# A change to a kernel

A Trainium2 kernel in raw Bass. Each change is traced through the code before it is run; then its result is given, and at the end why.

## The inputs

From the reference program:

~~~python
D_MODEL = 2048
BATCH = 1
SEQ = 1024
DEPTH = 1
MIX_WIDTH = D_MODEL
HEAD_DIM = 64
BLOCK = 128
ROPE_THETA = 10000.0
EPS = 1e-6
NEG_INF = -1e30
A_WIDTH = MIX_WIDTH // 2
A_VDIM = 2 * HEAD_DIM
A_HEADS = A_WIDTH // A_VDIM
A_SUB = HEAD_DIM
B_WIDTH = MIX_WIDTH - A_WIDTH
B_HEADS = B_WIDTH // HEAD_DIM
B_KV_HEADS = B_HEADS // 8
B_GROUP = B_HEADS // B_KV_HEADS
WINDOW = 128
SPLIT_SIZES = (
    A_HEADS * 2 * A_SUB,
    A_HEADS * 2 * A_SUB,
    A_WIDTH,
    A_WIDTH,
    B_HEADS * HEAD_DIM,
    B_KV_HEADS * HEAD_DIM,
    B_KV_HEADS * HEAD_DIM,
    B_WIDTH,
)
PROJ_WIDTH = sum(SPLIT_SIZES)
SPLIT_IDX = tuple(int(i) for i in np.cumsum(SPLIT_SIZES)[:-1])
kernel_name = "hymba_diffattn_swa_sinks_layer"
_drawn_inputs = setup_inputs
def setup_inputs(seed: int = 0) -> dict:
    key = jax.random.key(seed)
    ks = jax.random.split(key, 16)
    f32 = jnp.float32
    x = jax.random.normal(ks[0], (BATCH, SEQ, D_MODEL), f32)
    positions = jnp.broadcast_to(jnp.arange(SEQ, dtype=jnp.int32), (BATCH, SEQ))
    gain = lambda k, shape: 1.0 + 0.05 * jax.random.normal(k, shape, f32)
    return {
        "x": x,
        "positions": positions,
        "norm_w": gain(ks[1], (DEPTH, D_MODEL)),
        "w_in": jax.random.normal(ks[2], (DEPTH, D_MODEL, PROJ_WIDTH), f32) * D_MODEL ** -0.5,
        "q_norm_a": gain(ks[3], (DEPTH, A_SUB)),
        "k_norm_a": gain(ks[4], (DEPTH, A_SUB)),
        "lambda_q1": 0.1 * jax.random.normal(ks[5], (DEPTH, A_SUB), f32),
        "lambda_k1": 0.1 * jax.random.normal(ks[6], (DEPTH, A_SUB), f32),
        "lambda_q2": 0.1 * jax.random.normal(ks[7], (DEPTH, A_SUB), f32),
        "lambda_k2": 0.1 * jax.random.normal(ks[8], (DEPTH, A_SUB), f32),
        "subln_w": gain(ks[9], (DEPTH, A_VDIM)),
        "q_norm_b": gain(ks[10], (DEPTH, HEAD_DIM)),
        "k_norm_b": gain(ks[11], (DEPTH, HEAD_DIM)),
        "sinks": 0.5 * jax.random.normal(ks[12], (DEPTH, B_HEADS), f32),
        "w_out": jax.random.normal(ks[13], (DEPTH, MIX_WIDTH, D_MODEL), f32) * MIX_WIDTH ** -0.5,
    }
def setup_inputs(seed=0):
    import zlib
    import numpy as np
    out = dict(_drawn_inputs(seed))
    spreads = {}
    factors = {'q_norm_a': 2.742,
     'k_norm_a': 3.454,
     'lambda_q1': 200.0,
     'lambda_q2': 2.994,
     'lambda_k2': 4.603,
     'subln_w': 3.179,
     'q_norm_b': 8.0,
     'k_norm_b': 8.0,
     'sinks': 200.0}
    for name, (base, spread) in spreads.items():
        noise = np.random.default_rng([zlib.crc32(name.encode()), seed]).standard_normal(out[name].shape)
        drawn = base * np.exp(spread * noise) if base else spread * noise
        out[name] = __import__('jax').numpy.asarray(drawn.astype(out[name].dtype))
    for name, factor in factors.items():
        out[name] = (out[name] * factor).astype(out[name].dtype)
    return out
~~~

## The kernel

This version passes the check below. Parts that the changes do not touch are left out, as marked.

~~~python
import math
from contextlib import ExitStack
import concourse.bass as bass
import numpy as np
from concourse import mybir
F32 = mybir.dt.float32
F32R = mybir.dt.float32r
I32 = mybir.dt.int32
ALU = mybir.AluOpType
ACT = mybir.ActivationFunctionType
AX = mybir.AxisListType.X
P = 128
D = 2048
S = 1024
# ... lines 15 to 18 left out
AH = 8
BC = 4
# ... lines 21 to 29 left out
NQ_IN = 4 * (2 + 4 * (AH + BC))
N_AT_A = [1, 1, 1, 1, 2, 2, 2, 2]
KINDS = "A" * AH + "B" * BC
# ... lines 33 to 40 left out
OUT_TILES = [(g, kk) for g in range(len(GROUPS)) for kk in range(HALF_K)]
STORED = [g for g, (x, n) in enumerate(GROUPS) if x in OUT_OF]
NQ_OUT = NQ_IN + 8
RING_LOADS = {3: (4, 5), 6: (6, 7)}
RING_SPLITS = {0: (3,), 6: (4, 5), 8: (6, 7), 14: (8, 9)}
# ... lines 46 to 90 left out
    cur, prev, nxt = kind(first_it), kind(first_it - 1), kind(first_it + 1)
# ... lines 92 to 115 left out
    for it in range(-1, 13):
# ... lines 117 to 148 left out
def decoder_layer(nc, x, positions, norm_w, w_in, q_norm_a, k_norm_a, lambda_q1, lambda_k1,
# ... lines 150 to 163 left out
    with ExitStack() as ctx:
        def sb(name, shape, dt=F32):
            return ctx.enter_context(nc.sbuf_tensor(name, shape, dt))
        def sem(name):
            return ctx.enter_context(nc.semaphore(name))
# ... lines 169 to 184 left out
        with nc.sbuf_tensor("w_kv_lo", [P, 4, 512], F32R) as w_kv_lo:
            pass
        expd = sb("expd", [P, 2, S])
# ... lines 188 to 192 left out
        tbuf = sb("w_out_sums", [P, 4, 512])
        o_sb = sb("o_sb", [P, 256])
# ... lines 195 to 217 left out
        x_buf = [expd[:, :, :].rearrange("p a b -> p (a b)"), stage_rows[:, :]]
        ps_a = ctx.enter_context(nc.psum_tensor("ps_a", [P, 4, 512], F32))
        ps_b = ctx.enter_context(nc.psum_tensor("ps_b", [P, 4, 512], F32))
        p_proj = [ps_a[:, 0, :], ps_a[:, 1, :]]
        p_s = ps_a[:, 2:4, :]
# ... lines 223 to 226 left out
        def kv_sums(b):
            return ps_a[:, 2 * b:2 * b + 2, :].rearrange("p a (r c) -> p (a r) c", r=2)
        kv_raw = [a.rearrange("p a b -> p (a b)") for a in (w_raw[:, :, :], gate_y[:, :, :])]
        kv_raw += [stage_rows[:, 0:1024], stage_rows[:, 1024:2048]]
        def kv_part(Q):
            return kv_raw[Q // 2][:, (Q % 2) * 512:(Q % 2) * 512 + 512]
        def kv_weights(a, a_kv, Q):
            return a[:, Q, :] if Q < 4 else a_kv[:, Q - 4, :]
        names = """consts k_zeros ident_ready par_in lam_in lam_sum lam_exp pos_in ang rope_arg rope_ready
            x_sq x_pow x_scaled x_hi norm_in ones_ready norm_spread norm_copied kv_summed kv_read kv_lo_pool
            w_hi_ready w_lo_ready w_used
            tp_done tp_free sq_ready ss_ready norm_chain rs_ready
            t_hi v_hi_ready v_split s_done masked max_ready x_done sink_ready sink_exp
# ... lines 240 to 244 left out
        sm = {n: sem("s_" + n) for n in names}
# ... lines 246 to 301 left out
        def _(sp):
# ... lines 303 to 315 left out
            def load_ring(R):
                Q, n, kk = NQ_IN + R, R // 4, R % 4
                wait(sp, sm["w_lo_ready"], Q - 1)
                sp.dma_start(w_raw[:, Q % 2, :], w_out[0, kk * P:(kk + 1) * P, n * 512:(n + 1) * 512])\
                  .then_inc(w_in_sem[Q % 2], 16)
            def load_held(n):
                if n:
                    sp.wait_ge(sm["p1_summed"], 2)
                else:
                    sp.wait_ge(sm["w_used"], NQ_IN)
# ... lines 326 to 330 left out
            def load_w_out(j):
# ... lines 332 to 334 left out
                (x, n), Q = GROUPS[g], NQ_OUT + j
# ... lines 336 to 343 left out
                wait(sp, sm["w_lo_ready"], Q - 1)
                sp.dma_start(w_raw[:, Q % 2, :], src).then_inc(w_in_sem[Q % 2], 16)
# ... lines 346 to 349 left out
            def load_left(x, pair):
# ... lines 351 to 359 left out
                else:
                    sp.wait_ge(sm["w_used"], NQ_IN - 4 + (LEFT_AT[x][0] + hi - 1) // 4 + 1)
# ... lines 362 to 371 left out
            def load_row(k):
# ... lines 373 to 378 left out
                sp.dma_start(tbuf[:, c:c + 2, :].rearrange("p a t -> p (a t)"), scr_y[k * P:(k + 1) * P, :])\
                  .then_inc(y_row_in[k % 2], 16)
            def store_s3(k):
                sp.wait_ge(sm["s3_sum"], k + 1)
                sp.dma_start(scr_s[3, k * P:(k + 1) * P, :], tbuf[:, k % 2 * 2, :]).then_inc(sm["s3_stored"], 16)
            def load_rows(kk, b):
# ... lines 385 to 388 left out
                sp.dma_start(tbuf[:, 2 * b:2 * b + 2, :].rearrange("p a t -> p (a t)"), scr_y[r:r + P, :])\
                  .then_inc(sm["y_rows_in"], 16)
            def store_s(kk):
                sp.wait_ge(sm["s_sum"], 3 * kk + 3)
                sp.dma_start(scr_s[0:3, kk * P:(kk + 1) * P, :].rearrange("m r t -> r m t"), tbuf[:, 0:3, :])\
                  .then_inc(sm["s_stored"], 16)
            def load_blocks(it, h, blocks):
                wait(sp, sm["t_stored"], it * 128 + 64 * h)
                c = h * 512
                for m in blocks:
                    r0, c0 = ((0, 0), (0, 1024), (1024, 1024), (1024, 0))[m]
                    sp.dma_start(tbuf[:, m, :], w_out[0, bass.ds(it * P + r0, P), c0 + c:c0 + c + 512])\
                      .then_inc(sm["t_in"], 16)
            def store_sums(it, h, blocks):
                sp.wait_ge(sm["t_done"], it * 8 + (4 * h + 4))
                for m in blocks:
                    sp.dma_start(scr_t[m, bass.ds(it * P, P), h * 512:(h + 1) * 512], tbuf[:, m, :])\
# ... lines 406 to 410 left out
            def load_ahead(it, first, s):
                if first == len(KINDS) - 1:
                    if s in HELD_LOADS:
                        load_held(HELD_LOADS[s])
                    for R in RING_LOADS.get(s, ()):
                        load_ring(R)
# ... lines 417 to 546 left out
            def body(it, first):
                for s in range(16):
# ... lines 549 to 564 left out
                    back1 = step_at(i - 1, it, first)
                    back2 = step_at(i - 2, it, first)
                    if s % 2 == 0:
# ... lines 568 to 573 left out
                        if back1:
                            load_gate(back1)
# ... lines 576 to 631 left out
                x, n = GROUPS[STORED[e]]
                h, c = OUT_OF[x]
                c = 1024 * c + n * 512
                return a[h * 512:(h + 1) * 512, c:c + 512].rearrange("(r p) c -> p r c", r=4)
            def res_half(e, h):
                return x_buf[e % 2].rearrange("p (r c) -> p r c", r=4)[:, 2 * h:2 * h + 2, :]
            def load_res(e, h):
                if e >= 2:
                    sp.wait_ge(out_st[e % 2], 32 * (e // 2))
                sp.dma_start(res_half(e, h), part(x2, e)[:, 2 * h:2 * h + 2, :]).then_inc(res_in[e % 2], 16)
            def store_out(e, h):
                sp.wait_ge(sm["out_ready"], 4 * (STORED[e] - 2) + 2 * h + 2)
                sp.dma_start(part(out2, e)[:, 2 * h:2 * h + 2, :], res_half(e, h)).then_inc(out_st[e % 2], 16)
            iterations(sp, body, SP_PHASES)
            for j in range(16, len(OUT_TILES)):
                load_w_out(j + 4)
                if j in (16, 25):
                    store_s(6 if j == 16 else 7)
                if j in (18, 19):
                    load_rows(7, j - 18)
                if j in (21, 22):
                    load_p1(1, j - 21)
                if j in LEFT_LOADS:
                    load_left(*LEFT_LOADS[j])
                for e, at in RES_LOADS.items():
                    if j in at:
                        load_res(e, at.index(j))
                for e, g in enumerate(STORED[:-1]):
                    f = 8 * (g + 1) + (5 if e < 2 else 4)
                    if j in (f, f + 1):
                        store_out(e, j - f)
            e = len(STORED) - 1
            for r in range(4):
                sp.wait_ge(sm["out_ready"], 4 * (len(GROUPS) - 3) + r + 1)
                sp.dma_start(part(out2, e)[:, r], x_buf[e % 2][:, r * 512:(r + 1) * 512]).then_inc(out_st[e % 2], 16)
            for b in range(2):
                sp.wait_ge(out_st[b], 32 * (len(STORED) // 2) + (32 if b else 0))
                sp.wait_ge(gstored[b], 16 * (AH + 2 * BC))
                sp.wait_ge(ystored[b], 8 * NR * (AH + 2 * BC))
        @block.scalar
        def _(act):
            def split_w(Q, b4, w=512):
                wait(act, w_in_sem[b4 % 2], (Q - b4) * 8 + (16 * (b4 // 2 + 1) - 64))
                wait(act, sm["w_used"], Q - 7 if isinstance(Q, int) and Q < 12 else Q - 3)
                act.activation(w_hi[:, b4, 0:w], w_raw[:, b4 % 2, 0:w], ACT.Copy).then_inc(sm["w_hi_ready"], 1)
            def split_kv(Q):
                act.wait_ge(w_kv_in[Q // 2], 16)
                act.activation(kv_weights(w_hi, w_kv_hi, Q), kv_part(Q), ACT.Copy).then_inc(sm["w_hi_ready"], 1)
            def square_x(r):
                act.wait_ge(x_in[r % 3], 16 * (r // 3 + 1))
                act.activation(hT_lo[:, :, r * P:(r + 1) * P], x_raw[r % 3].rearrange("p (k t) -> p k t", k=KT),
                               ACT.Square, accum_out=ss_x[:, r:r + 1]).then_inc(sm["x_sq"], 1)
            def kv_out(b):
                wait(act, sm["w_used" if b else "kv_summed"], 8 if b else 1)
                if b:
                    wait(act, sm["ss_ready"], b)
                act.activation(gate_y[:, 0, :].rearrange("p (r c) -> p r c", r=4), kv_sums(b)[:, :, 0:P], ACT.Square)\
# ... lines 689 to 699 stand in the diff
                    act.wait_ge(sm["tp_done"], 4 * r + g + 1)
                    act.activation(hT_hi[:, 4 * g:4 * g + 4, r * P:(r + 1) * P],
                                   ps_b[:, g, :].rearrange("p (k t) -> p k t", k=4), ACT.Copy)\
                       .then_inc(sm["x_hi"], 1)
                if r + 2 < NR:
                    square_x(r + 2)
                if r == 6:
                    act.wait_ge(sm["rope_arg"], 2)
                    act.activation(cos_t[:, :, :], cos_t[:, :, :], ACT.Sin).then_inc(sm["rope_ready"], 1)
                    act.activation(sin_t[:, :, :], sin_t[:, :, :], ACT.Sin).then_inc(sm["rope_ready"], 1)
            kv_out(0)
            act.wait_ge(sm["lam_sum"], 1)
            act.activation(neg_lam[:, 2:4], neg_lam[:, 0:2], ACT.Exp).then_inc(sm["lam_exp"], 1)
            for Q in range(8, 10):
                split_w(Q, Q % 4)
            kv_out(1)
            def stage_free(before, b, it, first):
                if before is KV_TILES[1]:
                    wait(act, stored[b], 32)
                elif before["kind"] == "O":
                    wait(act, stored[b], (before["T"] + 1) * 16)
                elif before["turned"]:
                    n = use_number(("PT", before["p"], b), it, first)
                    wait(act, sm["tp_free"], n + 1)
                else:
                    wait(act, gstored[b], before["GT"] * 16 + 16)
            def evacuate(d, before, u, it, first):
                for b in range(2):
                    if b and d["kind"] == "O":
                        act.wait_ge(sm["p1_summed"], d["p"] + 1)
                    else:
                        wait(act, sm["w_used" if b else "pp_done"], u * 4 + 4 if b else u - 1)
                    stage_free(before, b, it, first)
                    if d["turned"] or d["kind"] == "O":
                        act.activation(stage[:, b, :], p_proj[b], ACT.Copy).then_inc(pp_copied[b], 1)
                    else:
                        act.activation(stage[:, b, :], p_proj[b], ACT.Tanh, scale=0.5).then_inc(pp_tanh[b], 1)
            def mask_high():
                act.wait_ge(sm["consts"], 8)
                act.wait_ge(sm["ident_ready"], 2)
                act.wait_ge(sm["pv_done"], AH * NR)
                for h in range(2):
                    act.activation(mask_r[:, h * 256:(h + 1) * 256], mask[:, :], ACT.Copy)
                act.activation(ident_r, ident[:, :], ACT.Copy).then_inc(sm["mask_high"], 1)
# ... lines 744 to 753 left out
            def body(it, first):
                Q0 = (it + 1) * 16 + 8
                for s in range(16):
                    i = s // 2
                    d, u, before = proj_tile(it, first, s)
                    last = first == len(KINDS) - 1
                    if last:
                        for R in RING_SPLITS.get(s, ()):
                            split_w(NQ_IN + R, R % 4)
                        for g in HELD_SPLITS.get(s, ()):
                            held_high(g)
                    elif d:
                        split_w(Q0 + (s + 2), (s + 2) % 4)
                    t = y_time(first, s)
                    a11_high(*{14: (0, 1), 16: (4, 5), 18: (6, 7)}.get(t, ()))
                    for k in S3_HIGHS.get(s, ()) if last else ():
                        high_of("S3", k)
                    if d:
                        if s % 4 == 3 and not last:
                            evacuate(d, before, u, it, first)
                    elif s < 4:
                        for j in range(4 * s + 2, 4 * s + 6):
                            if j == 8:
                                second_b(step_at(i - 1, it, first))
                            split_w(NQ_OUT + j, j % 4)
# ... lines 779 to 782 left out
                    back1 = step_at(i - 1, it, first)
# ... lines 784 to 787 left out
                    if s % 2 == 0:
                        if back2 and back2["k"] == "A":
                            wait(act, sm["o_pow"], back2["G"] * 4 + 4)
                            act.activation(o_sb[:, 0:P], o_sb[:, 0:P], ACT.Copy, scale=ss_o[:, 0:1])\
                               .then_inc(sm["o_ready"], 1)
                        if back1:
                            wait(act, sm["pv_done"], back1["G"])
                            for m, (lo, hi) in enumerate(at_spans(back1)):
                                name = ("AT", back1["i"], m)
# ... lines 797 to 799 left out
                        for g in HELD_SPLITS_LATE.get(s, ()) if last else ():
                            held_high(g)
                        if s == 14 and last:
# ... lines 803 to 805 left out
                        elif cur and (not last or s == 14):
                            exp_b(cur, it - AH)
                    else:
                        if cur and cur["k"] == "A":
                            exp_a(cur, 1)
                        if back1 and back1["k"] == "A":
                            wait(act, sm["pv_done"], back1["G"] + 1)
                            act.activation(o_sb[:, P:2 * P], p_o[:, P:2 * P], ACT.Copy).then_inc(sm["o_second"], 1)
                        elif back1 and d and not last:
                            second_b(back1)
# ... lines 816 to 822 left out
                        if last and s < 15:
                            hi_v(cur, it)
                        if last and s % 4 == 3 and s < 15:
                            evacuate(d, before, u, it, first)
                        if last and s < 15:
                            exp_b(cur, it - AH)
                        if back1 and last:
                            second_b(back1)
                        if back1 and back1["k"] == "A":
                            wait(act, sm["o_read"], back1["G"] * 2 + 2)
                            act.activation(p_o[:, 2 * P:3 * P], o_sb[:, 0:P], ACT.Square,
                                           scale=inv_sum[:, back1["i"] % 2, 0:1], accum_out=ss_o[:, 2:3])\
                               .then_inc(sm["o_squared"], 1)
                        if cur:
                            if not last or s == 15:
                                hi_v(cur, it)
                        if t == 15:
                            split_w(NQ_IN + 2, 2)
# ... lines 841 to 848 left out
            def out_work(j):
                for x, kk in split_at(j):
                    high_of(x, kk)
                for g in range(2):
                    r = j - (8 * (g + 1) + 3)
                    if 0 <= r < 4:
                        act.wait_ge(sm["w_used"], NQ_OUT + HALF_K * (g + 1))
                        act.wait_ge(sm["o_read"], 2 * NR * len(KINDS))
                        act.activation(z_sum[g][:, r, :], (ps_a, ps_b)[g][:, r, :], ACT.Copy).then_inc(sm["p7_copied"], 1)
# ... lines 858 to 882 left out
            def exp_a(st, c):
# ... lines 884 to 888 left out
                act.activation(expd[:, c, 0:w], flat[:, 0:w], ACT.Exp, bias=neg_max[:, c:c + 1],
                               accum_out=sums[:, c:c + 1]).then_inc(sm["x_done"], 1)
            def exp_b(st, j):
# ... lines 892 to 895 left out
                for r in range(2):
                    for p in range(2):
                        n = 2 * r + p
                        ins = act.activation(expd[:, st["i"] % 2, n * 256 + lo:n * 256 + 256],
# ... lines 900 to 904 left out
            for j in range(18, len(OUT_TILES)):
                split_w(NQ_OUT + j, j % 4)
                out_work(j)
        @block.tensor
        def _(pe):
# ... lines 910 to 915 left out
            def quarter(d, u, q, b, before):
# ... lines 917 to 927 left out
                if part_o:
                    n, second = d["p"] // 2, d["p"] % 2
                    t = slice((2 * second + b) * P, (2 * second + b + 1) * P)
                    for kk in (2 * q, 2 * q + 1):
                        if kk < 4:
                            b_hi, b_lo = w_hi[:, kk, :], w_lo[:, kk, :]
                            if b == 0 and not second:
                                pe.wait_ge(sm["w_lo_ready"], NQ_IN + 4 * n + kk + 1)
# ... lines 936 to 977 left out
            def scores_b(st, it, first):
# ... lines 979 to 983 left out
                last = first == len(KINDS) - 1
                if last:
                    pe.wait_ge(sm["mask_high"], 1)
                for r in range(2):
                    if last:
                        pe.matmul(p_s[:, r, :], ident_r, mask_r, start=True, stop=False)
                    for p in range(2):
                        mm = q_times_k(p_s[:, r, p * 256 + lo:p * 256 + 256],
                                       q_pair[:, (2 * r + p) * P:(2 * r + p + 1) * P], k_dup[0][:, t], kT_lo[0][:, t],
                                       not last, not last or p == 1)
                    mm.then_inc(sm["s_done"], 1)
            def turn_probs(st, it, first):
                i = st["i"]
                if st["k"] == "A":
                    wait(pe, sm["comb_done"], st["G"] + 1)
                    blocks = [expd[:, 1, b * P:(b + 1) * P] for b in range(i + 1)]
                else:
                    wait(pe, sm["probs_scaled"], st["G"] - (AH * NR - 1))
                    blocks = [expd[:, i % 2, n * 256 + b * P:n * 256 + (b + 1) * P]
# ... lines 1003 to 1010 left out
            def values(st, it, first):
                i = st["i"]
                last = ("AT", i, len(at_spans(st)) - 1)
                wait(pe, sm["v_split"], v_count(st["k"], st["unit"], i))
                wait(pe, sm["tp_free"], use_number(last, it, first) + 1)
# ... lines 1016 to 1032 left out
            def turn_o(st, it, first):
# ... lines 1034 to 1036 left out
                pe.transpose(p_tr[bank_of(name, first)][:, 0:P], o_sb[:, 0:P], ident[:, :])\
# ... lines 1038 to 1060 left out
            def out_rows(j, r):
# ... lines 1062 to 1064 left out
                return three((ps_a, ps_b)[g % 2][:, r, :], operand(hT_hi, x, kk)[:, t], operand(hT_lo, x, kk)[:, t],
# ... lines 1066 to 1086 left out
            def body(it, first):
                for s in range(16):
# ... lines 1089 to 1091 left out
                    back1 = step_at(i - 1, it, first)
# ... lines 1093 to 1096 left out
                    elif s < 4:
                        if s == 0:
                            first_tiles()
                            out_tile(2)
                            turn_probs(back1, it, first)
                            out_tile(3)
                        elif s == 1:
                            out_tile(4)
                            values(back1, it, first)
# ... lines 1106 to 1118 left out
                    last = first == len(KINDS) - 1
                    if last and s % 2 and i + 1 < NR:
                        turn_qk(cur["k"], i + 1, it, first)
                    if d:
                        quarter(d, u, s % 4, 1, before)
                    if s % 2 == 0:
                        if cur and cur["k"] == "A":
                            scores_a(cur, 0, it, first)
                        elif cur:
                            scores_b(cur, it, first)
                        if back1:
                            turn_probs(back1, it, first)
                        continue
                    if tb:
                        turn_tile(tb[0], tb[2], use_number(tb[1], it, first), bank_of(tb[1], first))
                    if cur and cur["k"] == "A":
                        scores_a(cur, 1, it, first)
                    if back1:
                        values(back1, it, first)
                    nk = cur["k"] if cur and i + 1 < NR else kind(first + 1) if i + 1 == NR else None
                    if nk and not last:
                        turn_qk(nk, (i + 1) % NR, it, first)
            def turn_x(r):
                for g in range(4):
                    n = 4 * r + g
                    pe.wait_ge(sm["x_scaled"], n + 1)
                    wait(pe, sm["tp_free"], n - 3)
                    for k in range(4):
                        f = (4 * g + k) * P
                        mm = pe.transpose(ps_b[:, g, k * P:(k + 1) * P], x_raw[r % 3][:, f:f + P], ident[:, :])
                    mm.then_inc(sm["tp_done"], 1)
            def kv_rows(r, half):
                dst = ps_a[:, r // 2, (r % 2) * 256:(r % 2) * 256 + 256]
                t = slice(r * P, (r + 1) * P)
                for kk in range(half * HALF_K, (half + 1) * HALF_K):
                    Q, c = kk // 2, slice(kk % 2 * 256, kk % 2 * 256 + 256)
                    if kk % 4 == 0:
                        pe.wait_ge(sm["tp_free"], 4 * r + kk // 4 + 1)
                    if r == 0 and Q % 2:
                        pe.wait_ge(sm["kv_lo_pool"], Q // 2 + 1)
                    elif r == 0:
                        pe.wait_ge(sm["w_lo_ready"], Q + 2)
                    mm = three(dst, hT_hi[:, kk, t], hT_lo[:, kk, t], kv_weights(w_hi, w_kv_hi, Q)[:, c],
                               kv_weights(w_lo, w_kv_lo, Q)[:, c], kk == 0, kk == KT - 1)
                    if r == NR - 1 and kk % 2:
                        mm.then_inc(sm["w_used"], 1)
                if half and r == 3:
                    mm.then_inc(sm["kv_summed"], 1)
# ... lines 1167 to 1173 stand in the diff
            for r in range(NR):
                kv_rows(r, 0)
                if r + 1 < NR:
                    turn_x(r + 1)
                kv_rows(r, 1)
            pe.wait_ge(sm["k_zeros"], 2)
            iterations(pe, body)
            last = range(len(OUT_TILES) - 4, len(OUT_TILES))
            for j in range(16, last[0]):
                out_tile(j)
            for r in range(4):
                for j in last:
                    if r == 0:
                        pe.wait_ge(sm["w_lo_ready"], NQ_OUT + j + 1)
                        left_ready(j)
                    mm = out_rows(j, r)
                mm.then_inc(sm["row_summed"], 1)
        @block.vector
        def _(dve):
            links = [0]
            def link(ins):
                links[0] += 1
                ins.then_inc(sm["ang"], 1)
                dve.wait_ge(sm["ang"], links[0])
            def tt(o, a, b, op):
                return dve.tensor_tensor(o, a, b, op)
            def split_w(Q, b4, w=512):
                wait(dve, sm["w_hi_ready"], Q + 1)
                tt(w_lo[:, b4, 0:w], w_raw[:, b4 % 2, 0:w], w_hi[:, b4, 0:w].bitcast(F32), ALU.subtract)\
                    .then_inc(sm["w_lo_ready"], 1)
            def split_kv(Q):
                dve.wait_ge(sm["w_hi_ready"], Q + 1)
                tt(kv_weights(w_lo, w_kv_lo, Q), kv_part(Q), kv_weights(w_hi, w_kv_hi, Q).bitcast(F32), ALU.subtract)\
                    .then_inc(sm["w_lo_ready"], 2)
            def copy_norm(g):
                dve.wait_ge(sm["norm_spread"], g + 1)
                dve.tensor_copy(norm_rows[:, g * 512:(g + 1) * 512], ps_a[:, g, :]).then_inc(sm["norm_copied"], 1)
            def scale_x(r):
                dve.wait_ge(sm["x_pow"], 3 * (r + 1))
                for g in range(4):
                    if r == 0:
                        if g + 2 < 4:
                            copy_norm(g + 2)
                        dve.wait_ge(sm["norm_copied"], g + 1)
                    c = slice(g * 512, (g + 1) * 512)
# ... lines 1219 to 1235 left out
            turns = o_sb[:, :]
# ... lines 1237 to 1294 left out
            for Q in range(8, 10):
                split_w(Q, Q % 4)
# ... lines 1297 to 1300 left out
            def a11_low(*ks):
                for k in ks:
                    low_of("A11", k)
            def sum_blocks(it, h, m):
# ... lines 1305 to 1308 left out
                b11, b12, b22, b21 = (tbuf[:, j, :] for j in range(4))
# ... lines 1310 to 1327 left out
            def sum_group(g, r):
# ... lines 1329 to 1336 left out
                ps = (ps_a, ps_b)[g % 2][:, r, :]
# ... lines 1338 to 1381 left out
                x3 = dst.rearrange("p (g c) -> p g c", g=8)
                tt(x3, p_tr[bank].rearrange("p (g c) -> p g c", g=8),
                   head_w[:, d["w"], :].unsqueeze(1).to_broadcast([P, 8, HD]), ALU.mult)\
                    .then_inc(sm["tp_free"], 1)
            def rotate(d, b, n):
                if not d["norm"]:
                    return
                seq = d["K"] * 2 + b
                dst = rows[:, b, :]
                x5 = dst.rearrange("p (r h f c) -> p r h f c", r=4, h=2, f=2)
                tmp = gate_y[:, 1, :] if d is KV_TILES[0] else p_tmp
                t5 = tmp.rearrange("p (r h f c) -> p r h f c", r=4, h=2, f=2)
                r4 = slice(4 * b, 4 * b + 4)
                sn = sin_t[:, r4, :].unsqueeze(2).to_broadcast([P, 4, 2, HALF])
                cs = cos_t[:, r4, :].unsqueeze(2).to_broadcast([P, 4, 4, HALF])
                if d is KV_TILES[0]:
                    wait(dve, sm["kv_read"], b + 1)
                    wait(dve, sm["norm_chain"], 3 * b)
                else:
                    wait(dve, sm["tp_free"], n + 1)
                wait(dve, sm["ss_ready"], seq + 1)
                tt(t5[:, :, :, 0, :], x5[:, :, :, 1, :], sn, ALU.mult)
                tt(t5[:, :, :, 1, :], x5[:, :, :, 0, :], sn, ALU.mult).then_inc(sm["norm_chain"], 1)
                x4 = dst.rearrange("p (r g c) -> p r g c", r=4, g=4)
                wait(dve, sm["norm_chain"], seq * 3 + 1)
                tt(x4, x4, cs, ALU.mult).then_inc(sm["norm_chain"], 1)
                wait(dve, sm["norm_chain"], seq * 3 + 2)
                tt(x5[:, :, :, 0, :], x5[:, :, :, 0, :], t5[:, :, :, 0, :], ALU.subtract)
                tt(x5[:, :, :, 1, :], x5[:, :, :, 1, :], t5[:, :, :, 1, :], ALU.add)\
                    .then_inc(sm["norm_chain"], 1)
            def max_a(st, c):
                i = st["i"]
                flat = p_s.rearrange("p a b -> p (a b)")
                last = flat[:, i * P:(i + 1) * P]
                n = st["G"] * 2 + (c + 1)
                wait(dve, sm["s_done"], n)
                tt(last, last, mask[:, P:2 * P], ALU.add).then_inc(sm["masked"], 1)
                wait(dve, sm["masked"], n)
                dve.tensor_reduce(neg_max[:, c:c + 1], flat[:, 0:(i + 1) * P], AX, ALU.max, negate=True)\
                   .then_inc(sm["max_ready"], 1)
            def mask_b(st):
                lo = P if st["i"] == 0 else 0
                for r in range(2):
                    wait(dve, sm["s_done"], st["G"] * 2 + (r + 1))
# ... lines 1426 to 1432 stand in the diff
                    wait(dve, sm["masked"], st["G"] * 2 + 2)
                else:
                    wait(dve, sm["s_done"], st["G"] * 2 + 2)
                sk = sink_t[:, bass.ds(j * 4, 4)].rearrange("t (p r) -> t r p", r=2)
# ... lines 1437 to 1442 stand in the diff
                dve.tensor_scalar(neg_max[:, 0:4], neg_max[:, 4:8], -1.0, None, ALU.mult)\
                   .then_inc(sm["sink_ready"], 1)
                wait(dve, sm["sink_ready"], gb * 4 + 3)
                tt(high, low, sk, ALU.add).then_inc(sm["sink_ready"], 1)
            def held_low(g):
                dve.wait_ge(sm["p1w_hi"], g + 1)
                tt(held(hT_lo, g), held(hT_lo, g).bitcast(F32), held(hT_hi, g).bitcast(F32), ALU.subtract)\
                    .then_inc(sm["p1w_lo"], 1)
            def lo_probs(st, it, first):
                for m, (lo, hi) in enumerate(at_spans(st)):
                    name = ("AT", st["i"], m)
                    if st["k"] == "A":
                        seq = st["unit"] * 12 + sum(N_AT_A[:st["i"]]) + m
                    else:
                        seq = (st["unit"] - AH) * 16 + (12 * AH + 2 * st["i"] + m)
                    wait(dve, sm["at_hi"], seq + 1)
                    tt(aT_lo[:, lo:hi], p_tr[bank_of(name, first)][:, 0:hi - lo], aT_hi[:, lo:hi].bitcast(F32),
                       ALU.subtract).then_inc(sm["tp_free"], 1)
            def lo_qk(nk, i, it, first):
                name = ("T", i)
                bank = p_tr[bank_of(name, first)]
                w = P if nk == "A" else 2 * P
                unit = it + 1 if i == 0 else it
                wait(dve, sm["t_hi"], (unit * NR + i) * 2 + 2)
                t = slice(i * P, (i + 1) * P)
                for c, h in enumerate(half_rows):
                    col = slice(c * w, (c + 1) * w)
                    ins = dve.scalar_tensor_tensor(q_pair[half_rows[1 - c], col], bank[h, 0:w], QSCALE,
                                                   q_pair[h, col].bitcast(F32), ALU.mult, ALU.subtract)
                if not new_kv(nk, unit):
                    ins.then_inc(sm["tp_free"], 1)
                    return
                if nk == "A":
                    for c, h in enumerate(half_rows):
                        ins = tt(kT_lo[c][h, t], bank[h, w:w + P], k_dup[c][h, t].bitcast(F32), ALU.subtract)
                else:
                    ins = tt(kT_lo[0][:, t], bank[:, w:w + P], k_dup[0][:, t].bitcast(F32), ALU.subtract)
                ins.then_inc(sm["tp_free"], 1)
            def combine(st):
                inv = inv_sum[:, st["i"] % 2, :]
                wait(dve, sm["x_done"], st["G"] * 2 + 2)
                dve.reciprocal(inv[:, 0:2], sums[:, 0:2]).then_inc(sm["comb_chain"], 1)
                wait(dve, sm["comb_chain"], st["G"] * 2 + 1)
                dve.tensor_scalar(coef[:, :], sums[:, 0:1], neg_lam[:, 5:6], inv[:, 1:2], ALU.mult, ALU.mult)\
                   .then_inc(sm["comb_chain"], 1)
                wait(dve, sm["comb_chain"], st["G"] * 2 + 2)
                w = (st["i"] + 1) * P
                dve.scalar_tensor_tensor(expd[:, 1, 0:w], expd[:, 1, 0:w], coef[:, :], expd[:, 0, 0:w],
                                         ALU.mult, ALU.add).then_inc(sm["comb_done"], 1)
            def sum_b(st):
                gb = st["G"] - AH * NR
                wait(dve, sm["sink_exp"], gb + 1)
                tt(sums[:, :], sums[:, :], sink_e[:, :], ALU.add).then_inc(sm["b_sum"], 1)
                wait(dve, sm["b_sum"], gb * 2 + 1)
                dve.reciprocal(inv_sum[:, st["i"] % 2, :], sums[:, :]).then_inc(sm["b_sum"], 1)
            def y_out(st, it, first):
                i = st["i"]
                wait(dve, gate_ld[i % 2], stored_before(st) + (16 if st["k"] == "A" else 32))
                if st["k"] == "A":
                    name, w = ("YT", i), P
                    wait(dve, sm["tp_done"], use_number(name, it, first) + 1)
                    dve.scalar_tensor_tensor(gate_y[:, i % 2, 0:w], p_tr[bank_of(name, first)][:, 0:w], sub_c[:, 1:2],
                                             gate_y[:, i % 2, 0:w], ALU.mult, ALU.mult).then_inc(sm["tp_free"], 1)
                else:
                    wait(dve, sm["o_second"], st["G"] + 1)
                    tt(p_o[0:HD, :], p_o[0:HD, :], o_second_b.bitcast(F32), ALU.add).then_inc(sm["o_joined"], 1)
                    wait(dve, sm["o_joined"], st["G"] - (AH * NR - 1))
                    dve.scalar_tensor_tensor(gate_y[0:HD, i % 2, :], p_o[0:HD, :], 0.5, gate_y[0:HD, i % 2, :],
                                             ALU.mult, ALU.mult).then_inc(sm["o_read"], 2)
            dve.wait_ge(sm["consts"], 8)
            kv_heads(1)
            dve.wait_ge(sm["rope_ready"], 2)
            for b in range(2):
                rotate(KV_TILES[0], b, None)
            def body(it, first):
                Q0 = (it + 1) * 16 + 8
                for s in range(16):
                    i = s // 2
                    d, u, before = proj_tile(it, first, s)
                    t = y_time(first, s)
                    cur = step_at(i, it, first)
                    back1 = step_at(i - 1, it, first)
                    back2 = step_at(i - 2, it, first)
# ... lines 1526 to 1532 stand in the diff
                    elif d:
                        split_w(Q0 + (s + 2), (s + 2) % 4)
                    elif s < 4:
                        for j in range(4 * s + 2, 4 * s + 6):
                            if j == 8:
# ... lines 1538 to 1544 stand in the diff
                        gate(d, 0)
                        gate(d, 1)
                    if s % 2 and cur and cur["k"] == "B" and not last:
                        sum_b(cur)
                    tb = turned_before(it, first, s)
                    late = norm_block_back(it, first, s, 1)
                    if s % 2 and cur and cur["k"] == "A":
                        max_a(cur, 1)
                    if tb:
                        n = use_number(tb[1], it, first)
                        rows_out(tb[0], tb[2], n, bank_of(tb[1], first))
                    if s % 2 == 0:
                        if cur and cur["k"] == "A":
                            max_a(cur, 0)
# ... lines 1559 to 1569 stand in the diff
                            tt(o_sb[:, 0:P], p_o[:, 0:P], o_sb[:, P:2 * P], ALU.add).then_inc(sm["o_read"], 2)
                        if cur and cur["k"] == "A":
                            combine(cur)
                        if back1 and back1["k"] == "B" and d and not last:
                            y_out(back1, it, first)
                        nk = cur["k"] if cur and i + 1 < NR else kind(first + 1) if i + 1 == NR else None
                        if nk:
                            lo_qk(nk, (i + 1) % NR, it, first)
                        if last:
                            sum_b(cur)
                            y_out(back1, it, first)
                        if t == 15:
                            split_w(NQ_IN + 2, 2)
                            a11_low(2, 3)
                    if tb and not norm_block_back(it, first, s, 0):
                        rotate(tb[0], tb[2], n)
                    if late:
                        rotate(late[0], 1, use_number(late[1], it, first))
                    if cur and cur["k"] == "A" and 2 <= s % 8 < 6:
                        sum_blocks(it, s // 8, s % 8 - 2)
            iterations(dve, body)
            for j in range(18, len(OUT_TILES)):
                split_w(NQ_OUT + j, j % 4)
                out_work(j)
            for r in range(4):
                add_before(len(STORED) - 1, r)
            for r in range(4):
                sum_group(len(GROUPS) - 1, r)
        @block.gpsimd
        def _(pool):
            pool.memset(o_sb[0:1, 0:P], 1.0).then_inc(sm["ones_ready"], 1)
            pool.memset(ident[:, :], 0.0).then_inc(sm["ident_ready"], 1)
            pool.memset(mask[:, :], 0.0).then_inc(sm["consts"], 1)
            for c, value in enumerate((-0.5, EPS, 1 / HD, 1 / D, 1 / P)):
                pool.memset(small[:, c, :], value).then_inc(sm["consts"], 1)
            pool.wait_ge(sm["ident_ready"], 1)
            pool.affine_select(out=ident[:, :], in_=ident[:, :], compare_op=ALU.not_equal, fill=1.0, base=0,
                               pattern=[[-1, P]], channel_multiplier=1).then_inc(sm["ident_ready"], 1)
            pool.wait_ge(sm["consts"], 6)
            pool.affine_select(out=mask[:, 0:P], in_=mask[:, 0:P], compare_op=ALU.is_gt, fill=NEG, base=0,
                               pattern=[[1, P]], channel_multiplier=-1).then_inc(sm["consts"], 1)
            pool.affine_select(out=mask[:, P:2 * P], in_=mask[:, P:2 * P], compare_op=ALU.is_ge, fill=NEG, base=0,
                               pattern=[[-1, P]], channel_multiplier=1).then_inc(sm["consts"], 1)
            def inv_rms(src, mean, dst, c, s, before):
# ... lines 1614 to 1623 left out
            for Q in range(1, 8, 2):
                pool.wait_ge(sm["w_hi_ready"], Q + 1)
                pool.tensor_tensor(kv_weights(w_lo, w_kv_lo, Q), kv_part(Q), kv_weights(w_hi, w_kv_hi, Q).bitcast(F32),
# ... lines 1627 to 1655 left out
            def sum_s3(k):
                pool.wait_ge(y_row_in[k % 2], 16 * (k // 2 + 1))
                c = k % 2 * 2
                pool.tensor_tensor(tbuf[:, c, :], tbuf[:, c, :], tbuf[:, c + 1, :], ALU.subtract).then_inc(sm["s3_sum"], 1)
            def sum_s(kk, m):
# ... lines 1661 to 1664 left out
                a11, a21, a12, a22 = (tbuf[:, j, :] for j in range(4))
# ... lines 1666 to 1672 left out
            def scale_probs(st):
                i, lo = st["i"], P if st["i"] == 0 else 0
                wait(pool, sm["b_sum"], (st["G"] - AH * NR) * 2 + 2)
                part = expd[:, i % 2, :].rearrange("p (n s) -> p n s", n=4)[:, :, lo:256]
# ... lines 1677 to 1681 left out
            def body(it, first):
                for s in range(16):
                    i = s // 2
                    cur = step_at(i, it, first)
                    back1 = step_at(i - 1, it, first)
                    last = first == len(KINDS) - 1
                    if s % 2 and last:
# ... lines 1689 to 1694 left out
                    if s % 2:
                        if back1 and back1["k"] == "A":
                            wait(pool, sm["o_squared"], back1["G"] + 1)
                            inv_rms(ss_o[:, 2:3], ss_o[:, 1:2], ss_o[:, 0:1], 4, sm["o_pow"], back1["G"] * 4)
                            wait(pool, sm["o_pow"], back1["G"] * 4 + 3)
                            pool.tensor_tensor(ss_o[:, 0:1], ss_o[:, 0:1], inv_sum[:, back1["i"] % 2, 0:1], ALU.mult)\
                                .then_inc(sm["o_pow"], 1)
                        if cur and not last:
# ... lines 1703 to 1708 left out
                    for k in S3_LOWS.get(s, ()) if first == len(KINDS) - 1 else ():
# ... lines 1710 to 1719 left out
_INS = ["x", "positions", "norm_w", "w_in", "q_norm_a", "k_norm_a", "lambda_q1", "lambda_k1", "lambda_q2",
# ... lines 1721 to 1737 left out
~~~

## The check

Each version is built for the chip and then run in the instruction-level simulator with its race detector on. The run must end, and the outputs must be finite and agree with the reference within bounds. A version can fail by a data race, a semaphore race, a deadlock, NaN or inf, wrong values, a read of memory that it has not written, or a refusal by the build. The simulator fills memory that was never written with NaN and refuses most reads of bytes that still belong to an earlier tile. The race detector takes semaphore waits and drains, with what follows from them, as order. Queue order serves between TensorE's matmuls and transposes, except in the row-tile case below; on another engine it does not order a compute instruction's write after an earlier compute instruction's read, whatever the distance. It also counts as data races, when nothing orders them, two engines on one PSUM bank and 32-partition quadrant, reads included; two matmuls from different row tiles of one tiling mode into one bank and quadrant; and two Pool instructions in which different Q7 cores both read or both write the same 16 partitions, the cores being counted from each operand's start partition. A wait on an engine's compute instruction covers its earlier compute instructions. Most reads of SBUF or PSUM bytes last written under another tensor's name are refused, padding included.

## Change 1, to the kernel above

~~~diff
--- before.py
+++ after.py
@@ -689,11 +689,11 @@
                    .then_inc(sm["sq_ready"], 1)
                 act.activation(stage[:, b, :].rearrange("p (r c) -> p r c", r=4), kv_sums(b)[:, :, P:2 * P], ACT.Copy)\
                    .then_inc(pp_copied[b], 2)
-            act.dma_start(tbuf[0:1, :, :].rearrange("p a t -> p (a t)"), norm_w[0:1, :]).then_inc(sm["norm_in"], 16)
+            act.dma_start(expd[0:1, :, :].rearrange("p a t -> p (a t)"), norm_w[0:1, :]).then_inc(sm["norm_in"], 16)
             square_x(0)
             for r in range(NR):
                 for g in range(4):
-                    for Q in ((0, 1, 2, 3), (4, 5), (6, 7), ())[g] if r == 0 else ():
+                    for Q in ((0, 1, 2, 3, 4, 5), (6, 7), (), ())[g] if r == 0 else ():
                         split_kv(Q)
                     if r == 0 and g == 2:
                         square_x(1)
@@ -1167,7 +1167,7 @@
             pe.wait_ge(sm["ones_ready"], 1)
             pe.wait_ge(sm["norm_in"], 16)
             for g in range(4):
-                pe.matmul(ps_a[:, g, :], o_sb[0:1, 0:P], tbuf[0:1, g, :], start=True, stop=True).then_inc(sm["norm_spread"], 1)
+                pe.matmul(ps_a[:, g, :], o_sb[0:1, 0:P], expd[0:1, g // 2, (g % 2) * 512:(g % 2) * 512 + 512], start=True, stop=True).then_inc(sm["norm_spread"], 1)
             pe.wait_ge(sm["ident_ready"], 2)
             turn_x(0)
             pe.wait_ge(sm["norm_copied"], 4)
@@ -1426,7 +1426,7 @@
                     part = p_s[:, r, :].rearrange("p (a b) -> p a b", a=2)[:, :, lo:256]
                     tt(part, part, mask[:, lo:256].unsqueeze(1).to_broadcast([P, 2, 256 - lo]), ALU.add)\
                         .then_inc(sm["masked"], 1)
-            def max_b(st, j, masked):
+            def max_b(st, j, masked, between=lambda: None):
                 lo = P if st["i"] == 0 else 0
                 gb = st["G"] - AH * NR
                 if masked:
@@ -1437,6 +1437,7 @@
                 low, high = (neg_max[:, n:n + 4].rearrange("t (r p) -> t r p", r=2) for n in (0, 4))
                 flat = p_s.rearrange("p a b -> p (a b)").rearrange("p (n s) -> p n s", n=4)
                 dve.tensor_reduce(neg_max[:, 0:4], flat[:, :, lo:256], AX, ALU.max).then_inc(sm["sink_ready"], 1)
+                between()
                 wait(dve, sm["sink_ready"], gb * 4 + 1)
                 tt(high, low, sk, ALU.max).then_inc(sm["sink_ready"], 1)
                 wait(dve, sm["sink_ready"], gb * 4 + 2)
@@ -1526,7 +1527,7 @@
                     to_gate = s % 2 and back2 and back2["k"] == "A"
                     last = first == len(KINDS) - 1
                     if last:
-                        for R in RING_SPLITS.get(s, ()):
+                        for R in RING_SPLITS.get(s, ()) if s in (0, 8) else ():
                             split_w(NQ_IN + R, R % 4)
                         for g in HELD_SPLITS.get(s, ()):
                             held_low(g)
@@ -1538,7 +1539,7 @@
                                 y_out(back1, it, first)
                             split_w(NQ_OUT + j, j % 4)
                             out_work(j)
-                    a11_low(*{14: (0, 1), 16: (4, 5), 18: (6, 7)}.get(t, ()))
+                    a11_low(*{14: (0, 1), 18: (6, 7)}.get(t, ()))
                     if to_gate:
                         y_out(back2, it, first)
                     if d and s % 4 == 3 and d["kind"] != "O" and not d["turned"]:
@@ -1559,11 +1560,15 @@
                         elif cur:
                             if not last:
                                 mask_b(cur)
-                            max_b(cur, it - AH, not last)
-                        if back1:
+                            max_b(cur, it - AH, not last, (lambda: lo_probs(back1, it, first)) if last else lambda: None)
+                        if back1 and not last:
                             lo_probs(back1, it, first)
+                        if t == 16:
+                            a11_low(4, 5)
                         for g in HELD_SPLITS_LATE.get(s, ()) if last else ():
                             held_low(g)
+                        for R in RING_SPLITS.get(s, ()) if last and s in (6, 14) else ():
+                            split_w(NQ_IN + R, R % 4)
                     else:
                         if back1 and back1["k"] == "A":
                             wait(dve, sm["o_second"], back1["G"] + 1)
~~~

### Trace

1. The diff in order.
 - ACT: the `norm_w` row DMA targets `expd[0:1]` instead of `tbuf[0:1]`; semaphore `norm_in` unchanged.
 - ACT: the `split_kv` schedule for r = 0 moves from (0-3),(4,5),(6,7),() to (0-5),(6,7),(),(); it touches `w_hi_ready`.
 - PE: the four norm matmuls read `expd[0:1, g // 2, ...]`.
 - DVE `max_b`: new hook `between()` after the reduce.
 - DVE body: `RING_SPLITS` for s in (6, 14) moves later in the same step; those for s in (0, 8) stay.
 - DVE body: `a11_low(4, 5)` at t = 16 moves after `lo_probs`.
 - DVE body: `lo_probs` in the last unit moves into `max_b`.

2. Shape of the new operand. `expd` is `[P, 2, S]` F32 with S = 1024, so row 0 holds 2048 values, as `norm_w[0:1, :]` does. For g = 0..3 the slices are (0, 0:512), (0, 512:1024), (1, 0:512), (1, 512:1024), which are the same 512-value pieces in order. lhsT `o_sb[0:1, 0:P]` and rhs both start at partition 0. The index rewrite closes by that arithmetic.

3. Who else owns these bytes? The allocation reads `with nc.sbuf_tensor("w_kv_lo", [P, 4, 512], F32R) as w_kv_lo: pass`, followed at once by `expd = sb("expd", [P, 2, S])`. The first is released on leaving its block and has 4*512*4 = 8192 bytes per partition. The second has 2*1024*4 = 8192 bytes. The next allocation takes the freed place, which is evidently why the block is empty: `w_kv_lo` and `expd` are one 8 KiB range. `w_kv_lo[:, j, :]` is then bytes 2048j to 2048j+2047, exactly the piece the norm matmul g = j now reads in partition 0.

4. Who writes `w_kv_lo`, and when? `kv_weights(a, a_kv, Q)` gives `a_kv[:, Q - 4, :]` for Q ≥ 4. Pool runs `for Q in range(1, 8, 2)` with `pool.wait_ge(sm["w_hi_ready"], Q + 1)` and then a `tensor_tensor` into `kv_weights(w_lo, w_kv_lo, Q)`. For Q = 5 it writes `w_kv_lo[:, 1, :]`, and for Q = 7 `w_kv_lo[:, 3, :]`. DVE's `split_kv` covers the even ones, Q = 4 going to piece 0 and Q = 6 to piece 2.

5. Does anything place Pool's Q = 5 write after PE's read of piece 1? The Pool wait needs `w_hi_ready` ≥ 6, i.e. ACT's `split_kv(0)` to `split_kv(5)`. With the old schedule, at r = 0: g = 0 issues Q 0..3, then `act.wait_ge(sm["tp_done"], 1)`, and only then Q 4, 5. `tp_done` = 1 comes from `turn_x(0)` on PE, which PE issues after the four norm matmuls. The Trainium skill's PSUM page says MATMULs start and complete in program order, so that chain would have covered the reads.

6. With the new schedule, g = 0 issues Q 0, 1, 2, 3, 4, 5 back to back, before any `tp_done` wait. Each `split_kv` waits only on `w_kv_in[Q // 2]` ≥ 16, a load. Before them ACT issues the norm DMA without waiting for it, and `square_x(0)`, which waits `x_in[0]`. So `w_hi_ready` reaches 6 with no printed edge from PE's norm matmuls, nor from `norm_in`.

7. Could another wait supply the edge? PE waits `ones_ready` and `norm_in`, which order PE after Pool's memset and the DMA, the wrong direction. `norm_spread` is waited by DVE's `copy_norm`; `norm_copied` by DVE and PE. The printed Pool wait for Q = 5 names only `w_hi_ready`. Pool lines 1614 to 1623 are left out and hold the rest of `inv_rms`; if a row-0 power call stands there, its natural input is `x_sq` from `square_x(0)`, again not PE. The SP loads behind `w_kv_in[2]` are partly left out; they fill `stage_rows[:, 0:1024]`, and no printed line ties them to the norm row.

8. The DVE side for Q = 4: its placement is left out. `scale_x(0)` contains `copy_norm(g + 2)`, so DVE may wait `norm_spread` first, which would protect piece 0. That does not help Pool's piece 1, because Pool's wait names an ACT count and ACT has waited on neither PE nor DVE by then.

9. Q = 6, 7 now follow the g = 0 `tp_done` ≥ 1 wait, so `w_hi_ready` ≥ 8 still implies the norm matmuls. Pieces 2 and 3 are covered. The exposure is Q = 5 for certain by the printed lines, and the norm DMA's write to piece 1 is likewise unordered with Pool's write. The two conflict on partition 0, bytes 2048 to 4095.

10. Timing only decides how it shows. If Pool writes early, PE would read bytes written under the name `w_kv_lo`, or the DMA would overwrite low parts. If late, the values are right, yet the detector takes semaphore waits as order and finds none.

11. `max_b` hook: `tensor_reduce` increments `sink_ready` to gb*4 + 1, then `lo_probs(back1)` waits `at_hi`. ACT's copies for back1 at even s follow `pv_done` and PE's `turn_probs(back1)`, which PE issues after `scores_b(cur)`. Neither needs this step's `sink_ready`, and in the last unit `exp_b` sits in the odd branch except at s = 14, after the AT copies. There is no cycle. In the last unit `back1` exists at s = 0 too, since `y_out(back1, ...)` is called unguarded there.

12. Ring moves: at s = 6 the split of R = 4, 5 and at s = 14 of R = 8, 9 still precede the next step, where `quarter` with n = 1 (s ≥ 8) would wait `NQ_IN + 4n + kk + 1`. `w_lo_ready` keeps its order within DVE, because `HELD_SPLITS` use `p1w_lo`. ACT's high split stays earlier, so `w_hi_ready` is met.

13. `a11_low(4, 5)` at t = 16, s = 0: `lo_probs(back1)` needs `turn_probs`, which PE issues after `scores_b(cur)`. Piece 4 is first plausible at `quarter` with q = 2, in s = 2. The bodies are left out; no cycle appears.

14. Weighing: the DVE reorderings hold by the printed waits. The moved norm row shares its bytes with `w_kv_lo`, and the earlier `split_kv(4)`, `split_kv(5)` remove the `tp_done` wait that would have ordered Pool's Q = 5 write after PE's norm read. The forecast is a data race on `expd`/`w_kv_lo` in the prologue, ranked above a refused read under another name, which needs a particular schedule.

Verdict before the run: it fails with a data race (chance of passing: 7 in 100).

### Result

The version failed with a data race.

~~~text
RaceCondition: Single-core race (core 0)
WRITE(w_kv_lo) without proper synchronization with prior op READ(expd) which is PE instruction #2, but this WRITE is only synchronized with PE instructions through #0.
Prior Instruction I-4792 :  PE Matmult out=[dt.float32@ps_a_set+512:[[2048, 128], [1, 512]]] in=[dt.float32@expd_set+512:[[2048, 1], [1, 512]], dt.float32@o_sb_set:[[256, 1], [1, 128]]] start_tensor_calc=True stop_tensor_calc=True tile_size=(32, 128) tile_position=(0, 0)  update:S[s_norm_spread]++1
Current Instruction I-15407 :  PL TensorTensor wait:S[s_w_hi_ready]>=6 out=[dt.float32r@w_kv_lo_set+512:[[2048, 128], [1, 512]]] in=[dt.float32@stage_rows_set+512:[[2048, 128], [1, 512]], dt.float32@w_kv_hi_set+512:[[2048, 128], [1, 512]]] op=AluOpType.subtract  update:S[s_kv_lo_pool]++1
~~~

## Trying a fix

Steps 5 and 6 found it: the `w_kv_lo` write at +512 waiting `s_w_hi_ready`>=6 is Pool's Q = 5, and the `expd` read at +512 is the norm matmul g = 1. Writers of `w_kv_lo` need `norm_spread`; DVE's `split_kv`, placed in left-out lines, gets it too.

~~~diff
--- before.py
+++ after.py
@@ -1203,4 +1203,6 @@
                     .then_inc(sm["w_lo_ready"], 1)
             def split_kv(Q):
+                if Q == 4:
+                    dve.wait_ge(sm["norm_spread"], 4)
                 dve.wait_ge(sm["w_hi_ready"], Q + 1)
                 tt(kv_weights(w_lo, w_kv_lo, Q), kv_part(Q), kv_weights(w_hi, w_kv_hi, Q).bitcast(F32), ALU.subtract)\
@@ -1628,4 +1630,6 @@
             x_rms(0)
             for Q in range(1, 8, 2):
+                if Q == 5:
+                    pool.wait_ge(sm["norm_spread"], 4)
                 pool.wait_ge(sm["w_hi_ready"], Q + 1)
                 pool.tensor_tensor(kv_weights(w_lo, w_kv_lo, Q), kv_part(Q), kv_weights(w_hi, w_kv_hi, Q).bitcast(F32),
~~~

`norm_spread` reaches 4 only after all four reads, and PE has waited for `norm_in`, so the row DMA is ordered as well. Those matmuls need only Pool's earlier `ones_ready` and the load, so neither wait closes a cycle, and no later increment disturbs the count. What remains is a fault hidden by the first stop, in the moved ring splits or in `lo_probs` inside `max_b`, whose surroundings are partly left out. Chance of passing: 83 in 100.

The patched version passed the check.

The run confirms that Pool's wait closes the reported race and that the moved row, schedule and DVE order pass together; it was not run on a chip. This cures the fault. Pool's count of 4 exceeds the 2 that Q = 5 needs. A wait for `norm_spread` in ACT's `split_kv(5)`, before its copy, would also order Pool's write; it was not run, and it would not order DVE's Q = 4. The DVE hunk, resting on left-out placement, was not tested alone.

## Why change 1 failed

The rule, from the check's text, is that between engines only waits and drains, with what follows from them, give order. Before the change the row lay in `tbuf`, and ACT's Q = 4, 5 also came after its first `tp_done` wait.

A run on the chip could go wrong too: the Trainium skill's architecture page calls unsynchronised access to one memory a real hazard.

The trace in hindsight. The forecast was right. Step 6 decided it, joined to steps 3 and 4.

One reason in step 12 is false: `quarter` with n = 1 waits for at most `NQ_IN + 8`, the splits through R = 7, so it is not the reader of R = 8, 9. Those are Q = `NQ_OUT` and `NQ_OUT` + 1, the first output tiles. The step's conclusion that the ring moves are safe held.

The result settles step 3's "evidently" about the shared range, and step 7's doubt over the left-out `inv_rms` lines: nothing there supplied the order. Step 8 rests on the unprinted placement of DVE's `split_kv`, and the runs do not show whether that side needed a wait. Step 13's "plausible" is a guess. The patched version keeps the DVE moves of steps 11 to 13, so they pass the check.

Step 9's second pair, the norm DMA against Pool's write, is closed in the patched version as well: PE waits for `norm_in` before the matmuls that raise `norm_spread`. Step 14's refused read did not show in either run.

To carry over. When a change moves a temporary into another buffer and also advances a producer's schedule, find every tensor sharing those bytes and check that each later writer's waits, with what follows from them, still imply that the temporary's last read is done.
